# A change to a kernel

A Trainium2 kernel in Tile for eight cores. Each change is traced through the code before it is run; then its result is given, and at the end why.

## The inputs

From the reference program:

~~~python
D_MODEL = 2048
BATCH = 1
SEQ = 256
DEPTH = 1
D_MIX = D_MODEL
RET_HEADS = 8
RET_DK = 128
RET_DV = 128
RET_QK_WIDTH = RET_HEADS * RET_DK
RET_WIDTH = RET_HEADS * RET_DV
RET_CHUNK = 128
SWA_HEADS = 16
SWA_KV_HEADS = 2
SWA_HEAD_DIM = 64
SWA_WIDTH = SWA_HEADS * SWA_HEAD_DIM
SWA_KV_WIDTH = SWA_KV_HEADS * SWA_HEAD_DIM
WINDOW = 128
MEM_LEN = 256
XA_HEADS = 4
XA_HEAD_DIM = D_MODEL // XA_HEADS
D_FF = 5632
ROPE_THETA = 10000.0
EPS = 1e-6
IN_SIZES = [RET_QK_WIDTH, RET_QK_WIDTH, RET_WIDTH, RET_WIDTH, SWA_WIDTH, SWA_KV_WIDTH, SWA_KV_WIDTH]
IN_COLS = sum(IN_SIZES)
IN_SPLITS = [int(v) for v in np.cumsum(IN_SIZES)[:-1]]
kernel_name = "hymba_retention_swa_macaron_block"
_drawn_inputs = setup_float32
def setup_float32(seed: int = 0) -> dict:
    key = jax.random.key(0)
    ks = jax.random.split(key, 24)
    f32 = jnp.float32
    L, D = DEPTH, D_MODEL
    def w(k, shape, fan_in):
        return jax.random.normal(k, shape, f32) * (fan_in ** -0.5)
    def gain(k, shape):
        return 1.0 + 0.02 * jax.random.normal(k, shape, f32)
    return {
        "x": jax.random.normal(ks[0], (BATCH, SEQ, D), f32),
        "mem": jax.random.normal(ks[1], (BATCH, MEM_LEN, D), f32),
        "ffn1_norm": gain(ks[2], (L, D)),
        "ffn1_w_gate": w(ks[3], (L, D, D_FF), D),
        "ffn1_w_up": w(ks[4], (L, D, D_FF), D),
        "ffn1_w_down": w(ks[5], (L, D_FF, D), D_FF),
        "mix_norm": gain(ks[6], (L, D)),
        "w_in": w(ks[7], (L, D, IN_COLS), D),
        "ret_gn_gain": gain(ks[8], (L, RET_WIDTH)),
        "swa_sinks": 0.5 * jax.random.normal(ks[9], (L, SWA_HEADS), f32),
        "w_out": w(ks[10], (L, D_MIX, D), D_MIX),
        "xa_norm": gain(ks[11], (L, D)),
        "mem_norm": gain(ks[12], (L, D)),
        "xa_wq": w(ks[13], (L, D, D), D),
        "xa_wkv": w(ks[14], (L, D, 2 * D), D),
        "xa_wo": w(ks[15], (L, D, D), D),
        "ffn2_norm": gain(ks[16], (L, D)),
        "ffn2_w_gate": w(ks[17], (L, D, D_FF), D),
        "ffn2_w_up": w(ks[18], (L, D, D_FF), D),
        "ffn2_w_down": w(ks[19], (L, D_FF, D), D_FF),
        "final_norm": gain(ks[20], (D,)),
    }
def setup_float32(seed=0):
    import zlib
    import numpy as np
    out = dict(_drawn_inputs(seed))
    spreads = {}
    factors = {'ffn1_norm': 5.414,
     'mix_norm': 3.41,
     'ret_gn_gain': 7.801,
     'swa_sinks': 62.656,
     'xa_norm': 8.0,
     'mem_norm': 8.0,
     'ffn2_norm': 7.964,
     'final_norm': 8.242}
    for name, (base, spread) in spreads.items():
        noise = np.random.default_rng([zlib.crc32(name.encode()), seed]).standard_normal(out[name].shape)
        drawn = base * np.exp(spread * noise) if base else spread * noise
        out[name] = __import__('jax').numpy.asarray(drawn.astype(out[name].dtype))
    for name, factor in factors.items():
        out[name] = (out[name] * factor).astype(out[name].dtype)
    return out
def setup_inputs():
    return {k: jnp.asarray(v).astype(jnp.bfloat16) for k, v in setup_float32(0).items()}
~~~

## The kernel

This version passes the check below. Parts that the changes do not touch are left out, as marked.

~~~python
import numpy as np
import ml_dtypes
from concourse import mybir
import concourse.bass as bass
from concourse.expressions import smin
from concourse.replica_groups import get_cc_xor_peer_info
G8 = [list(range(8))]
G2 = [[0, 1], [2, 3], [4, 5], [6, 7]]
BF = mybir.dt.bfloat16
F16 = mybir.dt.float16
F32 = mybir.dt.float32
U16 = mybir.dt.uint16
AF = mybir.ActivationFunctionType
ALU = mybir.AluOpType
AX = mybir.AxisListType
ET = mybir.EngineType
EPS = 1e-6
DUMP = None
def input_shard_spec():
    A = ("core_a", "core_b", "hbm")
    return {
        "ffn1_w_gate": (None, None, A),
# ... lines 23 to 37 left out
def make_tables():
    d = np.arange(128)
    pos = np.arange(256, dtype=np.float32)
    def rope_tab(dim):
# ... lines 42 to 46 left out
        return np.tile(cc, (128 // dim, 1)), np.tile(ss, (128 // dim, 1))
# ... lines 48 to 80 left out
def kernel(tc, ins, outs):
# ... lines 82 to 89 left out
    def dump(name, ap):
        if DUMP is not None:
            DUMP(name, ap)
    SYNC = mybir.DependencyInfo(mybir.DependencyClass.Sync, mybir.DependencyReason.DATA)
    clk = dict(pe=0.0, dve=0.0, act=0.0, pool=0.0, dma=0.0)
# ... lines 95 to 97 left out
    LAT = dict(pe=0.2, dve=0.13, act=0.13, pool=0.15)
    def ready(x):
        return rdy.get(x.tensor.name, 0.0)
    def account(e, outs_, ins_, cost):
        t = max([clk[e]] + [ready(x) for x in ins_]) + cost
        clk[e] = t
        for o in outs_:
            rdy[o.tensor.name] = t + LAT[e]
    class Eng:
        def __init__(self, name, eng):
            self.name, self.eng = name, eng
# ... lines 109 to 125 left out
    V, S, P = Eng("dve", nc.vector), Eng("act", nc.scalar), Eng("pool", nc.gpsimd)
    def mm(o, lhsT, rhs, start=True, stop=True):
        account("pe", [o], [lhsT, rhs], o.free_size() * (0.00052 if lhsT.dtype != F32 else 0.0021))
        pe_last[0] = nc.tensor.matmul(o, lhsT, rhs, start=start, stop=stop)
    def tr(o, src, eye):
        account("pe", [o], [src], o.free_size() * (0.00052 if src.dtype != F32 else 0.0021))
        pe_last[0] = nc.tensor.transpose(o, src, eye)
    def exchanged(stream, moves):
        sig = max(clk["pool"], arrived.get(stream, 0.0))
        clk["pool"] = sig + 0.2
        for ds, ss, us in moves:
            t = max([clk["pool"], sig + 1.2] + [ready(x) for x in ss])
            clk["pool"] = t + 0.1
            end = max(clk["dma"], t + 0.4) + us
            clk["dma"] = max(clk["dma"], clk["pe"]) + us
            for d in ds:
                rdy[d.tensor.name] = end + 0.9
            arrived[stream] = end + 0.7
# ... lines 144 to 149 left out
    ):
        def ps(dt=F32, n=512, name="ps"):
            return pp.tile([128, n], dt, name=name, tag="ps")
        def at(shape, dt, name, tag=None, bufs=None):
            return ap.tile(list(shape), dt, name=name, tag=tag or name, bufs=bufs)
        def big(name, shape, dt):
            return at(shape, dt, name, "big8", 3)
        def s4(name, shape, dt):
            return at(shape, dt, name, "s4", 7)
        def hg4(name):
            return at((128, 16, 128), F16, name, "hg4", 4)
        def two(name, shape, dt):
            return at(shape, dt, name, "two", 2)
        def one(name, shape=(128, 256), dt=F32):
            return at(shape, dt, name, "one", 6)
        def half(name, shape=(128, 128), dt=F32):
            return at(shape, dt, name, "half", 12)
        def qtr(name, shape=(128, 128), dt=F16):
            return at(shape, dt, name, "qtr", 6)
        def col(name, n=2):
            return at((128, n), F32, name, "col", 32)
        xtok = big("xtok", [128, 2, 2048], BF)
        xv = ins["x"][0].rearrange("(t p) n -> p t n", p=128)
# ... lines 173 to 186 left out
        CROW = (0, 128, 320, 448, 576, 256)
        GOFF = (0, 128, 768, 896, 1024)
        UOFF = (1152, 1280, 384, 512, 640)
        SEGS = (("gate", 0, 320, 0), ("up", 256, 448, 320), ("gate", 320, 384, 768), ("up", 0, 256, 1152))
        def gu_tile(n):
            return [wp.tile([128, 4, 1408], BF, name=f"{n}_w{q}", tag="wgu", bufs=4) for q in range(4)]
        def gu_load(W, n, k0, kn, seg):
            nm, lo, wd, dst = SEGS[seg]
            v = ins[f"{n}_w_{nm}"][0].rearrange("(k p) n -> p k n", p=128)
            kk = k0 % 4
            return nc.sync.dma_start(out=W[k0 // 4][:, kk : kk + kn, dst : dst + wd], in_=v[:, k0 : k0 + kn, lo : lo + wd])
        def w8(name, shape=(128, 16, 256)):
            return wp.tile(list(shape), BF, name=name, tag="w8", bufs=7)
# ... lines 200 to 213 left out
        loads = []
        late = {}
        avail = {}
        def later(us, f):
            loads.append((us, f))
        win = [None] * 3
# ... lines 220 to 226 left out
        def ld_win(s, kc):
            if kc == 0:
                win[s] = w8(f"win{s}")
            late[f"win{s}{kc}"] = True
            return nc.sync.dma_start(out=win[s][:, 8 * kc : 8 * kc + 8], in_=wiv[:, 8 * kc : 8 * kc + 8, bass.ds(segoff[s], 256)])
# ... lines 232 to 242 left out
        later(0.4, lambda: nc.sync.dma_start(out=mask[:], in_=mask_d[:]))
        def ld(key, f):
            def go():
                late[key], ins_ = f()
                return ins_
            return go
        def ld_mtok():
            t = big("mtok", [128, 2, 2048], BF)
            return t, nc.sync.dma_start(out=t[:], in_=ins["mem"][0].rearrange("(t p) n -> p t n", p=128))
        def ld_wkv(i):
            t = w8(f"wkv{i}")
            return t, nc.sync.dma_start(out=t[:], in_=ins["xa_wkv"][0].rearrange("(k p) n -> p k n", p=128)[:, :, bass.ds(pid * 256 + 2048 * i, 256)])
        def ld_wout():
            t = w8("wout")
            return t, nc.sync.dma_start(out=t[:], in_=ins["w_out"][0].rearrange("(k p) n -> p k n", p=128))
        def ld_wq():
            t = w8("wq", (128, 8, 512))
            return t, nc.sync.dma_start(out=t[:], in_=ins["xa_wq"][0].rearrange("(k p) n -> p k n", p=128))
        wov = ins["xa_wo"][0].rearrange("(k p) (s m c) -> p k s m c", p=128, s=8, m=2)
        def ld_wo(k):
            late[f"wo{k}"] = True
            if k == 0:
                late["wo"] = w8("wo", (128, 4, 1024))
            return nc.sync.dma_start(out=late["wo"][:, k].rearrange("p (s c) -> p s c", s=8), in_=wov[:, k, :, bass.ds(mm_, 1), :].rearrange("p s m c -> p s (m c)"))
        def ld_gu2(q, sg):
            late[f"gu{q}{sg}"] = True
            if q == 0 and sg == 0:
                late["f2W"] = gu_tile("f2")
            return gu_load(late["f2W"], "ffn2", 4 * q, 4, sg)
        def ld_dn2(c):
            late[f"dn{c}"] = True
            if c % 2 == 0:
                late[f"f2d{c // 2}"] = w8(f"f2d{c // 2}", (128, 2, 8, 256))
            t = late[f"f2d{c // 2}"]
            v = ins["ffn2_w_down"][0].rearrange("(r x) n -> x r n", x=704)
            if c < 5:
                return nc.sync.dma_start(out=t[:, c % 2], in_=v[CROW[c] : CROW[c] + 128])
            return nc.sync.dma_start(out=t[0:64, 1], in_=v[256:320])
        def gu2(qs, sgs=range(4)):
            for q in qs:
                for sg in sgs:
                    later(1.2, lambda q=q, sg=sg: ld_gu2(q, sg))
        later(3.2, ld("wk", lambda: ld_wkv(0)))
        gu2((0, 1))
        later(3.2, ld("wv", lambda: ld_wkv(1)))
        later(3.2, ld("wq", ld_wq))
        later(3.2, ld("wout", ld_wout))
        for k in range(4):
            later(1.6, lambda k=k: ld_wo(k))
        gu2((2, 3))
        for c in range(6):
            later(1.6, lambda c=c: ld_dn2(c))
        def pump(force=None):
            while loads and clk["dma"] < clk["pe"] + 2.0:
                us, f = loads.pop(0)
                before = set(late)
                i = f()
                tc.add_manual_dep(i.ins, pe_last[0].ins.name, SYNC, reason="pace")
                clk["dma"] = max(clk["dma"], clk["pe"]) + us
                for key in set(late) - before:
                    avail[key] = clk["dma"] + 2.2
# ... lines 304 to 324 left out
        def diag(c, name):
            dg = half(name + "_dg")
            V.tensor_scalar(dg[:], eye32[:], c, None, ALU.mult)
            return dg
        def spread(cols, name):
            pb = ps()
            for i, c in enumerate(cols):
                mm(pb[:, i * 128 : i * 128 + 128], ones32[:], diag(c, name)[:])
            return pb
# ... lines 334 to 369 left out
        def x_spread(T):
            r, s = rx[T]
            pb = spread([r[:], s[:]], "x")
            rhox[T] = half("rhox")
            V.tensor_copy(rhox[T][:], pb[:, 0:128])
            sx[T] = at([128, 128], F32, f"sx{T}")
            V.tensor_copy(sx[T][:], pb[:, 128:256])
            px = ps(BF, 1024)
            for b in range(2):
                tr(px[:, b * 128 : b * 128 + 128], h0[T][:, b * 128 : b * 128 + 128], eyeb[:])
            h = at([128, 2, 128], F32, "h0", "hs", 4)
            V.tensor_copy(h[:].rearrange("p b t -> p (b t)"), px[:, 0:256])
            h0[T] = h
        GROUPS = ((0, 1), (2, 3), (4, 5))
        def ffn_mm(pt, W, hg, gi, k):
            Wk = W[k // 4][:, k % 4]
            st, sp_ = k == 0, k == 15
            if gi < 2:
                a, b = GROUPS[gi]
                offs = (GOFF[a], GOFF[b], UOFF[a], UOFF[b])
            else:
                offs = (GOFF[4], UOFF[4], 256)
            for i, o in enumerate(offs):
                mm(pt[:, i * 128 : i * 128 + 128], Wk[:, o : o + 128], hg[:, k, :], start=(st and i == 0), stop=(sp_ and i == len(offs) - 1))
        def glu_parts(pt, gi, rho):
            n = 2 if gi < 2 else 1
            def part(g, u, rg, ru, sl, dst):
                gs = one("gs")
                us = half("us", (128, 256), F16)
                th = half("th", (128, 256), F16)
                v = lambda t: t[sl, 0 : 128 * n].rearrange("p (a b) -> p a b", a=n)
                V.tensor_tensor(v(gs), g.rearrange("p (a b) -> p a b", a=n), rg, ALU.mult)
                S.activation(th[sl, 0 : 128 * n], gs[sl, 0 : 128 * n], AF.Tanh, scale=0.5)
                V.tensor_tensor(v(us), u.rearrange("p (a b) -> p a b", a=n), ru, ALU.mult)
                return th, gs, us, sl, n, dst
            hl = half(f"hid{gi}", (128, 256), F16)
            bc = lambda lo, hi, m: rho[lo:hi, None, :].to_broadcast([hi - lo, m, 128])
            full, low = slice(0, 128), slice(0, 64)
            if gi < 2:
                return hl, [part(pt[:, 0:256], pt[:, 256:512], bc(0, 128, 2), bc(0, 128, 2), full, hl[:])]
            return hl, [
                part(pt[:, 0:128], pt[:, 128:256], bc(0, 128, 1), bc(0, 128, 1), full, hl[:, 0:128]),
                part(pt[0:64, 256:384], pt[64:128, 256:384], bc(0, 64, 1), bc(64, 128, 1), low, hl[0:64, 128:256]),
            ]
        def glu_done(parts):
            for th, gs, us, sl, n, dst in parts:
                w = half("w", (128, 256), F16)
                V.scalar_tensor_tensor(w[sl, 0 : 128 * n], th[sl, 0 : 128 * n], 1.0, gs[sl, 0 : 128 * n], ALU.add, ALU.mult)
                V.tensor_tensor(dst, w[sl, 0 : 128 * n], us[sl, 0 : 128 * n], ALU.mult)
        def residual(po, h, name, factor):
            hn = at([128, 2, 128], F32, name, "hs", 4)
            V.scalar_tensor_tensor(hn[:].rearrange("p b t -> p (b t)"), po, factor, h[:].rearrange("p b t -> p (b t)"), ALU.mult, ALU.add)
            return hn
        def gather(pairs, us, stream):
            with tc.collective(replica_groups=G8, shared_outs=[d for d, _ in pairs], sems=len(pairs), stream=stream) as cc:
                for i, (d, s_) in enumerate(pairs):
                    inc = cc.remote_dma_broadcast_einops(d, s_, remote_sem=cc.sems[i], repeat="R p f -> S p R f")
                    cc.wait_inc(cc.sems[i], inc, acquire=[d])
            exchanged(stream, [([d], [s_], us / len(pairs)) for d, s_ in pairs])
        def alltoall(dst, src, us, stream):
            with tc.collective(replica_groups=G8, shared_outs=[dst], sems=1, stream=stream) as cc:
                inc = cc.remote_dma_broadcast_einops(dst, src, remote_sem=cc.sems[0], rearrange="R p S f -> S p R f")
                cc.wait_inc(cc.sems[0], inc, acquire=[dst])
            exchanged(stream, [([dst], [src], us)])
        def norm_loc(h, gain, T):
            loc = half("hgloc", (128, 2, 128), F16)
            for b in range(2):
                V.scalar_tensor_tensor(loc[:, b], h[:, b], gain[:, b : b + 1], sx[T][:], ALU.mult, ALU.mult)
            return loc, square(h)
        def norm_send(loc, sq, name, T):
            hg = hg4("hg_" + name)
            pr_ = ps()
            for b in range(2):
                mm(pr_[0:1, 0:128], onesb[:, 0:1], sq[:, b], start=(b == 0), stop=(b == 1))
            row = half("ssrow", (1, 128))
            V.tensor_copy(row[:], pr_[0:1, 0:128])
            rows = half("ssr", (8, 128))
            with tc.collective(replica_groups=G8, shared_outs=[hg[:], rows[:]], sems=2, stream=T) as cc:
                d = hg[:].rearrange("p (r b) t -> p r (b t)", b=2)
                inc = cc.remote_dma_broadcast_einops(d, loc[:].rearrange("p b t -> p (b t)"), remote_sem=cc.sems[0], repeat="R p f -> S p R f")
                inc2 = cc.remote_dma_broadcast_einops(rows[:], row[:], remote_sem=cc.sems[1], repeat="R p f -> S (R p) f")
                cc.wait_inc(cc.sems[0], inc, acquire=[hg[:]])
                cc.wait_inc(cc.sems[1], inc2, acquire=[rows[:]])
            exchanged(T, [([hg[:]], [loc[:]], 1.5), ([rows[:]], [row[:]], 0.2)])
            return hg, rows
        def square(h):
            sq = half("sq", (128, 2, 128), BF)
            S.activation(sq[:], h[:], AF.Square)
            return sq
        def rho_task(rows, name, T, spread_too, more=None):
            yield "pe", [rows]
            pc = ps()
            mm(pc[:, 0:1], rows[:], ones32[0:8, 0:1])
            r = rstd_col(pc[:, 0:1], "rs_" + name)
            yield "dve", [r]
            rho = col("rho_" + name, 1)
            V.tensor_tensor(rho[:], r[:], isx[T][:], ALU.mult)
            if more is not None:
                m = col("rhom_" + name, 1)
                V.tensor_scalar(m[:], rho[:], more, None, ALU.mult)
                shared[f"rhom_{name}{T}"] = m
            shared[f"rho_{name}{T}"] = rho
            if spread_too:
                dg = diag(rho[:], name)
                yield "pe", [dg]
                pb = ps()
                mm(pb[:, 0:128], ones32[:], dg[:])
                o = half(name + "_bc")
                V.tensor_copy(o[:], pb[:, 0:128])
                shared[f"rb_{name}{T}"] = o
# ... lines 480 to 497 left out
        for k in range(4, 8):
            for gi in range(3):
                ffn_mm(fp[0][gi], f1W, hgx[0], gi, k)
            if k >= 6:
                for kk in range(4 * k - 24, 4 * k - 20):
                    ffn_mm(fp[1][0], f1W, hgx[1], 0, kk)
        for k in range(8, 16):
            for gi in range(3):
                ffn_mm(fp[0][gi], f1W, hgx[0], gi, k)
            ffn_mm(fp[1][0], f1W, hgx[1], 0, k)
            if k >= 14:
                x_spread(k - 14)
        clk["dma"] = clk["pe"] + 1.0
        shared = {}
        bc2 = lambda t: t[:, None, :].to_broadcast([128, 2, 128])
        v2 = lambda t: t.rearrange("p (a b) -> p a b", a=2)
        def rope(direct, rotated, cosT, sinT, name):
            t1, t2 = one("t1"), one("t2")
            V.tensor_tensor(v2(t2[:]), v2(rotated), bc2(sinT), ALU.mult)
            V.tensor_tensor(v2(t1[:]), v2(direct), bc2(cosT), ALU.mult)
            dst = at([128, 2, 128], F16, name)
            V.tensor_tensor(dst[:].rearrange("p a b -> p (a b)"), t1[:], t2[:], ALU.add)
            return dst
        def tables(T):
            yield "dve", [f"rb_n1{T}"]
            rb = shared[f"rb_n1{T}"]
            tabs = []
            for i, src in enumerate((coss, sins, cosr, sinr)):
                tb = at([128, 128], F32, f"rtab{i}")
                V.tensor_tensor(tb[:], src[:, T * 128 : T * 128 + 128], rb[:], ALU.mult)
                tabs.append(tb)
                shared[f"tab{i}{T}"] = tb
        def swa(T):
            nb = T + 1
            nk = 128 * nb
            ko = 128 * (1 - T)
            yield "pe", [f"SQ{T}", f"SKV{T}", f"tab1{T}"]
            SQ, SKV, rho = shared[f"SQ{T}"], shared[f"SKV{T}"], shared[f"rho_n1{T}"]
            tabs = [shared[f"tab{i}{T}"] for i in range(2)]
            pt = ps()
            mm(pt[:, 0:128], eye16, SQ[:])
            mm(pt[:, 128:256], sel[:, 0:128], SKV[:, 0])
            mm(pt[:, 256:384], pswa, SQ[:])
            mm(pt[:, 384:512], sel[:, 128:256], SKV[:, 0])
            pv = ps()
            mm(pv[:, 0:64], SKV[:, 1], sel[:, 256:320])
            sqk = rope(pt[:, 0:256], pt[:, 256:512], tabs[0], tabs[1], f"sqk{T}")
            shared["skr", T] = sqk
            sv = at([128, 64], F16, f"sv{T}")
            V.tensor_scalar(sv[:], pv[:, 0:64], rho[:], None, ALU.mult)
            shared["sv", T] = sv
            sm = at((128, 2, 257), F32, "sm")
            V.tensor_copy(sm[:, :, nk], sinkb[:])
            yield "pe", [sqk]
            scs = []
            for h in range(2):
                sc = ps()
                hp = slice(64 * h, 64 * h + 64)
                for t in range(nb):
                    mm(sc[:, t * 128 : t * 128 + 128], sqk[hp, 0, :], shared["skr", t][hp, 1, :])
                scs.append(sc)
# ... lines 559 to 568 left out
            for h in range(2):
                S.activation(pe[:, h, 0 : nk + 1], sm[:, h, 0 : nk + 1], AF.Exp, bias=nmx[:, h : h + 1], accum_out=ls[:, h : h + 1])
            yield "dve", [ls]
            rl = col("rl")
            V.reciprocal(rl[:], ls[:])
            pn = one("pn", (128, 2, 256), F16)
            for h in range(2):
                V.tensor_scalar(pn[:, h, 0:nk], pe[:, h, 0:nk], rl[:, h : h + 1], None, ALU.mult)
            yield "pe", [pn]
            ptp = ps(F16, 1024)
            for h in range(2):
                for kb in range(nb):
                    i = h * nb + kb
                    tr(ptp[:, i * 128 : i * 128 + 128], pn[:, h, kb * 128 : kb * 128 + 128], eye16)
            pT = one("pT", (128, 4, 128), F16)
            V.tensor_copy(pT[:, 0 : 2 * nb].rearrange("p a b -> p (a b)"), ptp[:, 0 : 256 * nb])
            yield "pe", [pT]
            pso = ps()
            for h in range(2):
                for kb in range(nb):
                    mm(pso[64 * h : 64 * h + 64, 0:128], shared["sv", kb][:], pT[:, h * nb + kb, :], start=(kb == 0), stop=(kb == nb - 1))
            mswa = qtr("mswa")
# ... lines 591 to 594 left out
        def ret(T):
            nb = T + 1
            nk = 128 * nb
            yield "pe", [f"QK{T}", f"VG{T}", f"tab3{T}"]
            QK, VG, rho, rb = shared[f"QK{T}"], shared[f"VG{T}"], shared[f"rho_n1{T}"], shared[f"rb_n1{T}"]
            pt = ps()
            mm(pt[:, 0:256], prot, QK[:].rearrange("p a b -> p (a b)"))
            mm(pt[:, 256:384], VG[:, 0], cmat)
            qk = rope(QK[:].rearrange("p a b -> p (a b)"), pt[:, 0:256], shared[f"tab2{T}"], shared[f"tab3{T}"], f"qk{T}")
            shared["kr", T] = qk
            v_ = at([128, 128], F16, f"v{T}")
            V.tensor_scalar(v_[:], pt[:, 256:384], rho[:], None, ALU.mult)
            shared["v", T] = v_
            yield "pe", [qk]
            sc = ps()
            for t in range(nb):
                mm(sc[:, t * 128 : t * 128 + 128], shared["kr", t][:, 1], qk[:, 0])
            rp = half("rp", (128, 256), F16)
            V.tensor_tensor(rp[:, 0:nk], sc[:, 0:nk], dmt[:, 128 * T : 128 * T + nk], ALU.mult)
            yield "dve", []
            gr = half("gr")
            V.tensor_tensor(gr[:], VG[:, 1], rb[:], ALU.mult)
            gth = half("gth")
            S.activation(gth[:], gr[:], AF.Tanh, scale=0.5)
            yield "pe", [rp]
            pro = ps()
            for t in range(nb):
                mm(pro[:, 0:128], rp[:, t * 128 : t * 128 + 128], shared["v", t][:], start=(t == 0), stop=(t == nb - 1))
            osq = qtr("osq")
            vs = col("vs", 1)
            S.activation(osq[:], pro[:, 0:128], AF.Square, accum_out=vs[:])
            yield "dve", [vs]
            grs = rstd_col(vs[:], "grs", scale=1.0 / 128)
            yield "dve", [gth]
            gw = half("gw")
            V.scalar_tensor_tensor(gw[:], gth[:], 1.0, gr[:], ALU.add, ALU.mult)
            gw2 = half("gw2")
            V.tensor_scalar(gw2[:], gw[:], hgn[:], None, ALU.mult)
            yield "dve", [grs]
            on = qtr("on")
            V.tensor_scalar(on[:], pro[:, 0:128], grs[:], None, ALU.mult)
            yield "pe", [on]
            ptr = ps(F16, 1024)
            tr(ptr[:, 0:128], on[:], eye16)
            mret = qtr("mret")
            V.tensor_tensor(mret[:], ptr[:, 0:128], gw2[:], ALU.mult)
            m = two("mix_ret", [128, 8, 128], F16)
            gather([(m[:], mret[:])], 0.75, 2 + T)
            shared[f"mret{T}"] = m
        def exchange(T, raw0, raw12):
            sq_, skv_ = qtr("SQ"), half("SKV", (128, 2, 128), F16)
            qk_, vg_ = half("QK", (128, 2, 128), F16), half("VG", (128, 2, 128), F16)
            with tc.collective(replica_groups=G8, alternate_barrier_sems=True, stream=4 + T, shared_outs=[sq_[:], skv_[:], qk_[:], vg_[:]], sems=2) as cc:
                for arm in tc.SwitchCoreId([ET.Pool], n=128):
                    m = arm.logical % 2
                    for x in (1, 0):
                        to = get_cc_xor_peer_info(arm.logical, x)
                        b = m ^ x
                        def send(dst, src, sem):
                            cc.remote_dma(dst, src, remote_sem=sem, pid=to.peer_pid, routing_id=to.peer_routing_id, dma_engine_mask=to.peer_dma_mask)
                        if m == 0:
                            send(sq_[:], raw0[:, b], cc.sems[0])
                            send(qk_[:], raw12[:, b], cc.sems[1])
                        else:
                            send(skv_[:], raw0[:], cc.sems[0])
                            send(vg_[:], raw12[:, b], cc.sems[1])
                cc.wait_inc(cc.sems[0], 32, acquire=[sq_[:], skv_[:]])
                cc.wait_inc(cc.sems[1], 32, acquire=[qk_[:], vg_[:]])
            exchanged(4 + T, [([sq_[:], skv_[:], qk_[:], vg_[:]], [raw0[:], raw12[:]], 0.8)])
            shared[f"SQ{T}"], shared[f"SKV{T}"], shared[f"QK{T}"], shared[f"VG{T}"] = sq_, skv_, qk_, vg_
        def chain(T):
            p = 2 * T
            if T == 1:
                for gi in (1, 2):
                    for k4 in range(0, 16, 8):
                        for k in range(k4, k4 + 8):
                            ffn_mm(fp[1][gi], f1W, hgx[1], gi, k)
                        yield "pe", []
            hl = []
            for gi in range(3):
                h, pr_ = glu_parts(fp[T][gi], gi, rhox[T])
                yield "dve", [pr_[-1][0]]
                glu_done(pr_)
                hl.append(h)
                if gi < 2:
                    yield "dve", [fp[T][gi + 1]]
            xs = s4("dxs", [128, 16, 128], F16)
            xr = s4("dxr", [128, 8, 256], F16)
            for q in range(4):
                yield "pe", hl
                po = ps(name="po")
                for c in range(6):
                    np_ = 128 if c < 5 else 64
                    for j in range(4):
                        n = (4 * q + j) * 128
                        w = f1d[c // 2][0:np_, c % 2, n : n + 128]
                        mm(po[:, j * 128 : j * 128 + 128], w, hl[c // 2][0:np_, (c % 2) * 128 : (c % 2) * 128 + 128], start=(c == 0 and j == 0), stop=(c == 5 and j == 3))
                dst = xs[:, 4 * q : 4 * q + 4].rearrange("p a b -> p (a b)")
                if q % 2 == 0:
                    V.tensor_scalar(dst, po[:], 0.25, None, ALU.mult)
                else:
                    S.activation(dst, po[:], AF.Copy, scale=0.25)
            alltoall(xr[:], xs[:].rearrange("p (s b) t -> p s (b t)", b=2), 1.5, T)
            yield "pe", [xr]
            po = ps(name="po")
            for r in range(8):
                mm(po[:, 0:256], eyeb[:], xr[:, r], start=(r == 0), stop=(r == 7))
            h1 = residual(po[:, 0:256], h0[T], "h1", 1.0)
            loc, sq = norm_loc(h1, g_own["mix"], T)
            yield "pe", [sq]
            hg1, rows = norm_send(loc, sq, "n1", T)
            yield [(rho_task(rows, "n1", T, True), p), (tables(T), p)]
            pa, pbk = ps(), ps()
            raw0 = half("raw0", (128, 2, 128), F16)
            raw12 = one("raw12", (128, 2, 2, 128), F16)
            for b in range(2):
                yield "pe", [hg1, "win01"]
                for k in range(16):
                    mm(pa[:, b * 128 : b * 128 + 128], win[0][:, k, b * 128 : b * 128 + 128], hg1[:, k, :], start=(k == 0), stop=(k == 15))
# ... lines 714 to 716 left out
                    yield "pe", [f"win{1 + s}1"]
                    i = 2 * b + s
                    for k in range(16):
                        mm(pbk[:, i * 128 : i * 128 + 128], win[1 + s][:, k, b * 128 : b * 128 + 128], hg1[:, k, :], start=(k == 0), stop=(k == 15))
            S.activation(raw12[:].rearrange("p b s t -> p (b s t)"), pbk[:], AF.Copy)
            exchange(T, raw0, raw12)
            yield [(swa(T), p), (ret(T), p)]
            wout = None
            po = None
            for s, key in ((0, f"mret{T}"), (1, f"mswa{T}")):
                yield "pe", [key, "wout"]
                if s == 0:
                    wout = late["wout"]
                    po = ps(name="po")
                m = shared[key]
                for r in range(8):
                    for b in range(2):
                        mm(po[:, b * 128 : b * 128 + 128], wout[:, s * 8 + r, b * 128 : b * 128 + 128], m[:, r], start=(s == 0 and r == 0 and b == 0), stop=(s == 1 and r == 7 and b == 1))
            h2 = residual(po[:, 0:256], h1, "h2", 1.0)
            loc, sq = norm_loc(h2, g_own["xa"], T)
            yield "pe", [sq]
            hg2, rows = norm_send(loc, sq, "n2", T)
            yield [(rho_task(rows, "n2", T, False, 512.0 ** -0.5), p)]
            yield "pe", [hg2, "Af"]
            Af = shared["Af"]
            sc = ps()
            for k in range(16):
                mm(sc[:, 0:256], hg2[:, k], Af[:, k], start=(k == 0), stop=(k == 15))
            yield "dve", [sc]
            mx = col("xmx", 1)
            V.tensor_reduce(mx[:], sc[:, 0:256], AX.X, ALU.max)
            yield "dve", [mx, f"rhom_n2{T}"]
            rhoc = shared[f"rhom_n2{T}"]
            nmx = col("xnmx", 1)
# ... lines 751 to 769 left out
            for q in range(2):
                pt = ps()
                for j in range(4):
                    S_ = 4 * q + j
                    for mb in range(2):
                        mm(pt[:, j * 128 : j * 128 + 128], Bl[:, mb, S_ * 128 : S_ * 128 + 128], pT[:, mb], start=(mb == 0), stop=(mb == 1))
                dst = xs[:, 4 * q : 4 * q + 4].rearrange("p a b -> p (a b)")
                if q == 0:
                    V.tensor_copy(dst, pt[:])
                else:
                    S.activation(dst, pt[:], AF.Copy)
            alltoall(xr[:], xs[:], 0.8, T)
            yield "pe", [xr]
            po = ps(name="po")
            for b in range(2):
                for hh in range(4):
                    mm(po[:, b * 128 : b * 128 + 128], eyeb[:], xr[:, 2 * hh + b], start=(hh == 0), stop=(hh == 3))
            h3 = residual(po[:, 0:256], h2, "h3", 1.0)
            loc, sq = norm_loc(h3, g_own["ffn2"], T)
            yield "pe", [sq]
            hg3, rows = norm_send(loc, sq, "n3", T)
            yield [(rho_task(rows, "n3", T, True), p)]
            hida = []
            for gi in range(3):
                for k8 in range(0, 16, 8):
                    yield "pe", [hg3, "gu33"]
                    if k8 == 0:
                        f2W = late["f2W"]
                        pt = ps(name="fps")
                    for k in range(k8, k8 + 8):
                        ffn_mm(pt, f2W, hg3, gi, k)
                hd = s4(f"hida{gi}", [128, 8, 256], F16)
                hida.append(hd)
                yield [(glu2(pt, gi, T, hd), p)]
            po = None
            for c in range(6):
                yield "pe", [f"hida{c // 2}{T}", "dn5"]
                if c == 0:
                    po = ps(name="po")
                for r in range(8):
                    for b in range(2):
                        np_ = 128 if c < 5 else 64
                        wsrc = late[f"f2d{c // 2}"][0:np_, c % 2, r, b * 128 : b * 128 + 128]
                        rhs = hida[c // 2][0:np_, r, (c % 2) * 128 : (c % 2) * 128 + 128]
                        mm(po[:, b * 128 : b * 128 + 128], wsrc, rhs, start=(c == 0 and r == 0 and b == 0), stop=(c == 5 and r == 7 and b == 1))
            h4 = residual(po[:, 0:256], h3, "h4", 0.25)
            yall = big(f"yall{T}", [128, 8, 258], U16)
            nc.gpsimd.memset(yall[:], 0)
            loc, sq = norm_loc(h4, g_own["final"], T)
            yield "pe", [sq]
            yt = ps(F16, 1024)
            for b in range(2):
                tr(yt[:, b * 128 : b * 128 + 128], loc[:, b], eye16)
# ... lines 823 to 845 left out
            for i, eng in enumerate((nc.sync, nc.scalar)):
                V.tensor_scalar(yo[:, 4 * i : 4 * i + 4], yall[:, 4 * i : 4 * i + 4, 0:256].bitcast(F16), rho[:], None, ALU.mult)
                eng.dma_start(out=out[0, T * 128 : T * 128 + 128, 1024 * i : 1024 * i + 1024], in_=yo[:, 4 * i : 4 * i + 4].rearrange("p r c -> p (r c)"))
        def glu2(pt, gi, T, hd):
            yield "dve", [pt, f"rb_n3{T}"]
            hl, parts = glu_parts(pt, gi, shared[f"rb_n3{T}"])
            yield "dve", [parts[-1][0]]
            glu_done(parts)
            if gi < 2:
                gather([(hd[:], hl[:])], 1.5, T if gi == 0 else 2 + T)
            else:
                gather([(hd[:, :, 0:128], hl[:, 0:128]), (hd[0:64, :, 128:256], hl[0:64, 128:256])], 1.1, T)
            shared[f"hida{gi}{T}"] = hd
        def memory():
# ... lines 860 to 881 left out
            for q in range(8):
# ... lines 883 to 887 left out
                        mm(pt[:, o : o + 128], mtok[:, t, (2 * q + k) * 128 : (2 * q + k) * 128 + 128], dg[t][:], start=(k + t == 0), stop=(k + t == 2))
                if q % 2 == 0:
                    V.tensor_tensor(hgm[:, 2 * q : 2 * q + 2, :], pt[:].rearrange("p (k t) -> p k t", k=2), gT[:, 2 * q : 2 * q + 2, None].to_broadcast([128, 2, 256]), ALU.mult)
                else:
                    for k in range(2):
                        S.activation(hgm[:, 2 * q + k, :], pt[:, 256 * k : 256 * k + 256], AF.Copy, scale=gT[:, 2 * q + k : 2 * q + k + 1])
            kvl = two("kvl", [128, 2, 2, 256], F16)
            kvf = s4("kvf", [128, 2, 4, 256], F16)
            for i, key in enumerate(("wk", "wv")):
                pt = None
                for b in range(2):
                    for k8 in range(0, 16, 8):
                        yield "pe", [hgm, key]
                        if pt is None:
                            pt = ps()
                        for k in range(k8, k8 + 8):
                            mm(pt[:, b * 256 : b * 256 + 256], late[key][:, k, b * 128 : b * 128 + 128], hgm[:, k, :], start=(k == 0), stop=(k == 15))
                S.activation(kvl[:, i].rearrange("p b t -> p (b t)"), pt[:], AF.Copy)
            pair_exchange(kvf, [kvl[:, 0], kvl[:, 1]], lambda m, i: kvf[:, i, 2 * m : 2 * m + 2])
            wqT = None
            for e in range(4):
                yield "pe", ["wq"]
                if wqT is None:
                    wqT = big("wqT", [128, 4, 1024], BF)
                pt = ps(BF, 1024)
                for k in range(8):
                    tr(pt[:, k * 128 : k * 128 + 128], late["wq"][:, k, e * 128 : e * 128 + 128], eyeb[:])
                V.tensor_copy(wqT[:, e, 0:512], pt[:, 0:512])
                S.activation(wqT[:, e, 512:1024], pt[:, 512:1024], AF.Copy)
            Al = s4("Al", [128, 8, 256], F16)
            Af = big("Af", [128, 16, 256], F16)
            for k2 in range(4):
                yield "pe", [kvf, wqT]
                pt = ps()
                for kk in range(2):
                    k = 2 * k2 + kk
                    for e in range(4):
                        mm(pt[:, kk * 256 : kk * 256 + 256], wqT[:, e, k * 128 : k * 128 + 128], kvf[:, 0, e], start=(e == 0), stop=(e == 3))
                S.activation(Al[:, 2 * k2 : 2 * k2 + 2].rearrange("p a b -> p (a b)"), pt[:], AF.Copy)
            pair_exchange(Af, [Al[:]], lambda m, i: Af[:, 8 * m : 8 * m + 8])
            shared["Af"] = Af
            Bl = s4("Bl", [128, 2, 1024], F16)
            for mb in range(2):
                for nb in range(2):
                    yield "pe", ["wo3"]
                    pt = ps()
                    for e in range(4):
                        mm(pt[:], kvf[:, 1, e, mb * 128 : mb * 128 + 128], late["wo"][:, e, nb * 512 : nb * 512 + 512], start=(e == 0), stop=(e == 3))
                    S.activation(Bl[:, mb, nb * 512 : nb * 512 + 512], pt[:], AF.Copy)
            shared["Bl"] = Bl
        def pair_exchange(dst, locs, slot):
            with tc.collective(replica_groups=G8, alternate_barrier_sems=True, stream=6, shared_outs=[dst[:]], sems=1) as cc:
                for arm in tc.SwitchCoreId([ET.Pool], n=128):
                    m = arm.logical % 2
                    for x in (1, 0):
                        to = get_cc_xor_peer_info(arm.logical, x)
                        for i, l in enumerate(locs):
                            cc.remote_dma(slot(m, i), l, remote_sem=cc.sems[0], pid=to.peer_pid, routing_id=to.peer_routing_id, dma_engine_mask=to.peer_dma_mask)
                cc.wait_inc(cc.sems[0], 32 * len(locs), acquire=[dst[:]])
            exchanged(6, [([dst[:]], locs, 1.5)])
        class Task:
            def __init__(self, gen, prio):
                self.gen, self.prio, self.eng, self.need = gen, prio, "pe", []
                self.name = gen.__name__
            def start(self):
                t = clk[self.eng]
                for x in self.need:
                    if isinstance(x, str):
                        if x in shared:
                            t = max(t, ready(shared[x][:]))
                        elif x in avail:
                            t = max(t, avail[x])
                        else:
                            return None
                    else:
                        t = max(t, ready(x[:]))
                return t
        tasks = [Task(chain(0), 0), Task(chain(1), 2), Task(memory(), 1)]
        while tasks:
            pump()
            cand = [(st + 0.15 * t.prio, i) for i, t in enumerate(tasks) for st in [t.start()] if st is not None]
            if not cand:
                clk["pe"] += 0.5
                continue
            t = tasks[min(cand)[1]]
            n0, t0 = pe_last[0], t.start()
            try:
                y = next(t.gen)
                while isinstance(y, list):
                    tasks += [Task(g, p) for g, p in y]
                    for k in tasks[-len(y):]:
                        k.eng, k.need = next(k.gen)
                    y = next(t.gen)
                t.eng, t.need = y
            except StopIteration:
                tasks.remove(t)
            if DUMP is not None and pe_last[0] is not n0:
                DUMP(("seg", t.prio, t.name, t0, clk["pe"], pe_last[0].ins.name))
        while loads:
            clk["dma"] = clk["pe"]
            pump()
~~~

## The check

Each version is built for the chip and then run in the instruction-level simulator with its race detector on. The run must end, and the outputs must be finite and agree with the reference within bounds. A version can fail by a data race, a semaphore race, a deadlock, NaN or inf, wrong values, a read of memory that it has not written, or a refusal by the build. The simulator fills memory that was never written with NaN and refuses most reads of bytes that still belong to an earlier tile. Tile gives a tile its slot at its first write; tiles of one tag take their slots in the order in which the code first writes them, while other ready work may be reordered; a deadlock over slots is found when the kernel is built.

## Change 1, to the kernel above

~~~diff
--- before.py
+++ after.py
@@ -284,8 +284,8 @@
                     later(1.2, lambda q=q, sg=sg: ld_gu2(q, sg))
         later(3.2, ld("wk", lambda: ld_wkv(0)))
         gu2((0, 1))
+        later(3.2, ld("wq", ld_wq))
         later(3.2, ld("wv", lambda: ld_wkv(1)))
-        later(3.2, ld("wq", ld_wq))
         later(3.2, ld("wout", ld_wout))
         for k in range(4):
             later(1.6, lambda k=k: ld_wo(k))
@@ -509,6 +509,7 @@
                 x_spread(k - 14)
         clk["dma"] = clk["pe"] + 1.0
         shared = {}
+        left = {0: 80.0, 1: 84.0, 2: 75.0}
         bc2 = lambda t: t[:, None, :].to_broadcast([128, 2, 128])
         v2 = lambda t: t.rearrange("p (a b) -> p a b", a=2)
         def rope(direct, rotated, cosT, sinT, name):
@@ -663,13 +664,14 @@
             exchanged(4 + T, [([sq_[:], skv_[:], qk_[:], vg_[:]], [raw0[:], raw12[:]], 0.8)])
             shared[f"SQ{T}"], shared[f"SKV{T}"], shared[f"QK{T}"], shared[f"VG{T}"] = sq_, skv_, qk_, vg_
         def chain(T):
-            p = 2 * T
+            p = T
             if T == 1:
                 for gi in (1, 2):
                     for k4 in range(0, 16, 8):
                         for k in range(k4, k4 + 8):
                             ffn_mm(fp[1][gi], f1W, hgx[1], gi, k)
                         yield "pe", []
+            left[T] = 80.0
             hl = []
             for gi in range(3):
                 h, pr_ = glu_parts(fp[T][gi], gi, rhox[T])
@@ -695,6 +697,7 @@
                 else:
                     S.activation(dst, po[:], AF.Copy, scale=0.25)
             alltoall(xr[:], xs[:].rearrange("p (s b) t -> p s (b t)", b=2), 1.5, T)
+            left[T] = 68.0
             yield "pe", [xr]
             po = ps(name="po")
             for r in range(8):
@@ -704,6 +707,7 @@
             yield "pe", [sq]
             hg1, rows = norm_send(loc, sq, "n1", T)
             yield [(rho_task(rows, "n1", T, True), p), (tables(T), p)]
+            left[T] = 63.0
             pa, pbk = ps(), ps()
             raw0 = half("raw0", (128, 2, 128), F16)
             raw12 = one("raw12", (128, 2, 2, 128), F16)
@@ -720,12 +724,14 @@
                         mm(pbk[:, i * 128 : i * 128 + 128], win[1 + s][:, k, b * 128 : b * 128 + 128], hg1[:, k, :], start=(k == 0), stop=(k == 15))
             S.activation(raw12[:].rearrange("p b s t -> p (b s t)"), pbk[:], AF.Copy)
             exchange(T, raw0, raw12)
+            left[T] = 56.0
             yield [(swa(T), p), (ret(T), p)]
             wout = None
             po = None
             for s, key in ((0, f"mret{T}"), (1, f"mswa{T}")):
                 yield "pe", [key, "wout"]
                 if s == 0:
+                    left[T] = 44.0
                     wout = late["wout"]
                     po = ps(name="po")
                 m = shared[key]
@@ -738,6 +744,7 @@
             hg2, rows = norm_send(loc, sq, "n2", T)
             yield [(rho_task(rows, "n2", T, False, 512.0 ** -0.5), p)]
             yield "pe", [hg2, "Af"]
+            left[T] = 38.0
             Af = shared["Af"]
             sc = ps()
             for k in range(16):
@@ -779,6 +786,7 @@
                 else:
                     S.activation(dst, pt[:], AF.Copy)
             alltoall(xr[:], xs[:], 0.8, T)
+            left[T] = 31.0
             yield "pe", [xr]
             po = ps(name="po")
             for b in range(2):
@@ -789,6 +797,7 @@
             yield "pe", [sq]
             hg3, rows = norm_send(loc, sq, "n3", T)
             yield [(rho_task(rows, "n3", T, True), p)]
+            left[T] = 27.0
             hida = []
             for gi in range(3):
                 for k8 in range(0, 16, 8):
@@ -801,6 +810,7 @@
                 hd = s4(f"hida{gi}", [128, 8, 256], F16)
                 hida.append(hd)
                 yield [(glu2(pt, gi, T, hd), p)]
+            left[T] = 15.0
             po = None
             for c in range(6):
                 yield "pe", [f"hida{c // 2}{T}", "dn5"]
@@ -813,6 +823,7 @@
                         rhs = hida[c // 2][0:np_, r, (c % 2) * 128 : (c % 2) * 128 + 128]
                         mm(po[:, b * 128 : b * 128 + 128], wsrc, rhs, start=(c == 0 and r == 0 and b == 0), stop=(c == 5 and r == 7 and b == 1))
             h4 = residual(po[:, 0:256], h3, "h4", 0.25)
+            left[T] = 6.0
             yall = big(f"yall{T}", [128, 8, 258], U16)
             nc.gpsimd.memset(yall[:], 0)
             loc, sq = norm_loc(h4, g_own["final"], T)
@@ -891,9 +902,10 @@
                 else:
                     for k in range(2):
                         S.activation(hgm[:, 2 * q + k, :], pt[:, 256 * k : 256 * k + 256], AF.Copy, scale=gT[:, 2 * q + k : 2 * q + k + 1])
+            left[2] = 66.0
             kvl = two("kvl", [128, 2, 2, 256], F16)
-            kvf = s4("kvf", [128, 2, 4, 256], F16)
-            for i, key in enumerate(("wk", "wv")):
+            kf, vf = (s4(n, (128, 4, 256), F16) for n in ("kf", "vf"))
+            def project(i, key):
                 pt = None
                 for b in range(2):
                     for k8 in range(0, 16, 8):
@@ -903,7 +915,9 @@
                         for k in range(k8, k8 + 8):
                             mm(pt[:, b * 256 : b * 256 + 256], late[key][:, k, b * 128 : b * 128 + 128], hgm[:, k, :], start=(k == 0), stop=(k == 15))
                 S.activation(kvl[:, i].rearrange("p b t -> p (b t)"), pt[:], AF.Copy)
-            pair_exchange(kvf, [kvl[:, 0], kvl[:, 1]], lambda m, i: kvf[:, i, 2 * m : 2 * m + 2])
+            yield from project(0, "wk")
+            pair_exchange(kf, [kvl[:, 0]], lambda m, i: kf[:, 2 * m : 2 * m + 2])
+            left[2] = 58.0
             wqT = None
             for e in range(4):
                 yield "pe", ["wq"]
@@ -914,25 +928,30 @@
                     tr(pt[:, k * 128 : k * 128 + 128], late["wq"][:, k, e * 128 : e * 128 + 128], eyeb[:])
                 V.tensor_copy(wqT[:, e, 0:512], pt[:, 0:512])
                 S.activation(wqT[:, e, 512:1024], pt[:, 512:1024], AF.Copy)
+            left[2] = 54.0
+            yield from project(1, "wv")
+            pair_exchange(vf, [kvl[:, 1]], lambda m, i: vf[:, 2 * m : 2 * m + 2])
+            left[2] = 48.0
             Al = s4("Al", [128, 8, 256], F16)
             Af = big("Af", [128, 16, 256], F16)
             for k2 in range(4):
-                yield "pe", [kvf, wqT]
+                yield "pe", [kf, wqT]
                 pt = ps()
                 for kk in range(2):
                     k = 2 * k2 + kk
                     for e in range(4):
-                        mm(pt[:, kk * 256 : kk * 256 + 256], wqT[:, e, k * 128 : k * 128 + 128], kvf[:, 0, e], start=(e == 0), stop=(e == 3))
+                        mm(pt[:, kk * 256 : kk * 256 + 256], wqT[:, e, k * 128 : k * 128 + 128], kf[:, e], start=(e == 0), stop=(e == 3))
                 S.activation(Al[:, 2 * k2 : 2 * k2 + 2].rearrange("p a b -> p (a b)"), pt[:], AF.Copy)
             pair_exchange(Af, [Al[:]], lambda m, i: Af[:, 8 * m : 8 * m + 8])
             shared["Af"] = Af
+            left[2] = 40.0
             Bl = s4("Bl", [128, 2, 1024], F16)
             for mb in range(2):
                 for nb in range(2):
                     yield "pe", ["wo3"]
                     pt = ps()
                     for e in range(4):
-                        mm(pt[:], kvf[:, 1, e, mb * 128 : mb * 128 + 128], late["wo"][:, e, nb * 512 : nb * 512 + 512], start=(e == 0), stop=(e == 3))
+                        mm(pt[:], vf[:, e, mb * 128 : mb * 128 + 128], late["wo"][:, e, nb * 512 : nb * 512 + 512], start=(e == 0), stop=(e == 3))
                     S.activation(Bl[:, mb, nb * 512 : nb * 512 + 512], pt[:], AF.Copy)
             shared["Bl"] = Bl
         def pair_exchange(dst, locs, slot):
@@ -944,7 +963,7 @@
                         for i, l in enumerate(locs):
                             cc.remote_dma(slot(m, i), l, remote_sem=cc.sems[0], pid=to.peer_pid, routing_id=to.peer_routing_id, dma_engine_mask=to.peer_dma_mask)
                 cc.wait_inc(cc.sems[0], 32 * len(locs), acquire=[dst[:]])
-            exchanged(6, [([dst[:]], locs, 1.5)])
+            exchanged(6, [([dst[:]], locs, 0.75 * len(locs) if len(locs[0].shape) > 3 else 1.0)])
         class Task:
             def __init__(self, gen, prio):
                 self.gen, self.prio, self.eng, self.need = gen, prio, "pe", []
@@ -962,10 +981,10 @@
                     else:
                         t = max(t, ready(x[:]))
                 return t
-        tasks = [Task(chain(0), 0), Task(chain(1), 2), Task(memory(), 1)]
+        tasks = [Task(chain(0), 0), Task(chain(1), 1), Task(memory(), 2)]
         while tasks:
             pump()
-            cand = [(st + 0.15 * t.prio, i) for i, t in enumerate(tasks) for st in [t.start()] if st is not None]
+            cand = [(st - 0.02 * left[t.prio], i) for i, t in enumerate(tasks) for st in [t.start()] if st is not None]
             if not cand:
                 clk["pe"] += 0.5
                 continue
@@ -983,6 +1002,6 @@
                 tasks.remove(t)
             if DUMP is not None and pe_last[0] is not n0:
                 DUMP(("seg", t.prio, t.name, t0, clk["pe"], pe_last[0].ins.name))
-        while loads:
-            clk["dma"] = clk["pe"]
-            pump()
+        assert not loads
+        if DUMP is not None:
+            print("MODEL END", clk)
~~~

### Trace

1. Hunks in order.
   - The load list moves `wq` ahead of `wv` (tag `w8`, 7 slots).
   - A `left` dict is added, keyed 0, 1, 2, and set at stages of `chain` and `memory`.
   - `p = T` replaces `2 * T`.
   - `kvf` (one `s4` tile) becomes `kf` and `vf` (two `s4` tiles).
   - The projection loop becomes the generator `project`.
   - One pair exchange becomes two, so stream 6 carries three.
   - `wv` is projected after the `wqT` transposes.
   - The modelled exchange cost changes.
   - Task priorities and the candidate score change.
   - The trailing load loop becomes `assert not loads`.

2. Are the `left` keys complete? The score reads `left[t.prio]`. The top tasks have prio 0, 1, 2, and subtasks get `p = T`, so 0 or 1. `left = {0: 80.0, 1: 84.0, 2: 75.0}` precedes every task. No KeyError, and the numbers only order the trace.

3. Can `assert not loads` fire? The printed list ends with `for c in range(6): later(1.6, lambda c=c: ld_dn2(c))`. `pump` pops from the front, and each chain yields `"dn5"`, whose `start()` returns None until `avail` holds it. When `dn5` is issued, every printed load has been popped. If nothing is startable, `clk["pe"] += 0.5` lets `pump` go on. It closes for the printed list.

4. Shapes of the new exchange. `kvl` is [128,2,2,256], so `kvl[:, 0]` is [128,2,256]. `kf[:, 2 * m : 2 * m + 2]` is [128,2,256]. For m=0 it fills 0:2, for m=1 it fills 2:4. The x loop sends to the peer and to itself, so each core receives both halves and all four e rows are written. `cc.wait_inc(cc.sems[0], 32 * len(locs), ...)` is now 32: two arrivals of 16, which agrees with two sends per receiver. The old call had two locs and waited for 64.

5. Readers of the split tiles. Al reads `kf[:, e]`, e=0..3, as [128,256] moving data; formerly `kvf[:, 0, e]`. Bl reads `vf[:, e, mb*128 : ...]`, a [128,128] stationary operand; formerly `kvf[:, 1, e, ...]`. kf comes from `project(0,"wk")`, vf from `project(1,"wv")`, so the values map one to one. The Bl loop yields only on `"wo3"`, which sets the traced order; vf's exchange is traced earlier, and `acquire=[dst[:]]` gives the dependency Tile tracks.

6. Is a buffer overwritten while sent? `kvl[:, 0]` is being read by the first exchange while `S.activation(kvl[:, i]...)` with i=1 writes bytes 1024 to 2047 per partition. The sent half is bytes 0 to 1023. Disjoint, no hazard.

7. `project` creates `pt` per call, with first write at its first matmul. Within b=0 columns 0:256 start at k=0; b=1 starts columns 256:512 after b=0 has stopped. The b=1 start clears the bank's bits, but the b=0 group is complete and its data stays. Closed.

8. Three collectives on stream 6 with `alternate_barrier_sems=True`: does the third, using the first's barrier semaphore again, meet leftover signals? Each wait needs its peer's send, which needs the group's barrier. If signals alternate between two semaphores, a core reaching the third has passed the second, which all cores must have entered. Streams 0 and 1 carry far more collectives each. How the builder places ready signals is not printed, and the Trainium skill does not say; nothing printed shows a fault.

9. Tag `s4`, 7 slots. In order: dxs and dxr for T=0 and 1 (four), kf, vf, Al make seven; Bl is the eighth and needs a slot freed by kf, dead after Al, or by a dx tile, which ends at the h1 sum without needing Bl. The cross-attention buffers come later, partly in left-out lines. If they are `s4`, vf, Al, Bl plus two pairs is seven, with kf dead after Al. During the second FFN, Bl plus one pair plus three hida is six. No slot cycle follows.

10. Tag `two`, 2 slots. `kvl` now lives until the second exchange, longer than before, and `mix_ret` uses the same tag. If the swa mix also does (left out), chain 0's second mix waits for kvl. kvl's release needs the wv load, the memory PE work and the second exchange that sends it; none of these needs a mix tile directly. In the model the loads from wk to wv alone put wv near 22 us after the pump starts; the loads queued before wk, partly left out, come on top. Suspicion weakened.

11. Tag `w8`, 7 slots: three f1d (assumed), three win, wk. The next tile is now wq, formerly wv. If its slot is an f1d slot, the load waits for chain(1)'s down products. A cycle would need the `wqT` transposes' `ps` tile to be traced before a chain(1) `po` tile: first writes of tag `ps` keep code order, so `po` would wait for the transposes, which wait for the wq load. When are they traced? Loads from wk to wq: 3.2 + 8·1.2 + 3.2 = 16 us, plus 1.0 and 2.2, near 19 us at the least, since the loads queued before wk come on top.

12. Chain(1) by then: initial score credit 0.02·84 = 1.68 against 1.60 and 1.50, so its gi=1,2 products (about 4.3 + 3.2 us) are traced first. Both chains' downs are about 6.4 us each, with credit 1.60 against memory's 1.32 or 1.16. That sums to about 20 us of PE, and chains win ties. The old scoring charged chain(1) 0.30 and memory 0.15 and had wv in this very slot. The new scoring moves chain(1) earlier, which reduces the danger; exact interleaving depends on left-out parts.

13. Does wqT collide with hgm? `wqT` is `big`, 3 slots. xtok and mtok are done before; hgm (its allocation is left out) now lives through the wv projection. If hgm is `big`, wqT takes xtok's slot and Af takes mtok's, so hgm need not be released first.

14. Closer-running chains on `half` (12): SKV, QK, VG twice is six, n1_bc two, then gr, gth and gw; holders release through work already traced. `ps`: six fp tiles early leave two banks for short tiles; later pa, pbk twice plus one memory tile is five. No cycle found.

15. Operands remain matmul, activation and DMA forms already legal for their engines, and space does not grow, as the tag slots are unchanged.

16. Weighing: no certain fault was found. The riskiest new access is the wq load into a reused `w8` slot ahead of the transposes; what closes it is the score `st - 0.02 * left[t.prio]` with `left[T] = 80.0`, which traces chain(1)'s downs first. The remaining danger is a slot deadlock in the changed interleaving. The forecast is a pass.

Verdict before the run: it passes the check (chance of passing: 69 in 100).

### Result

The version deadlocked.

~~~text
concourse.bass_interp.DeadlockException: Deadlock detected!
Tile us_741 (needed by I-745, InstTensorTensor from kernel.py::112) is waiting for a slot of tag 'half' of pool 'act' (bufs=12); all of that tag's slots are held by hid0_675, hid0_695, hid1_685, hid1_710, rhox_515, th_720, th_726, th_736, th_742, us_719, us_725, us_735.
If the tiles on a line above must be live at the same time, raise bufs= for their tag or give some of them another tag.
Core 0, ins I-747, InstTensorScalarPtr from kernel.py::112 deadlocked waiting for instruction I-745, InstTensorTensor from kernel.py::112 to start in instruction I-747
Core 0, ins I-748, InstTensorTensor from kernel.py::112 deadlocked waiting for instruction I-747, InstTensorScalarPtr from kernel.py::112 to complete in instruction I-748
Core 0, ins I-759, InstTensorTensor from concourse/kernels/
~~~

## Trying a fix

The message puts twelve tiles in tag `half` (bufs=12) and `us_741` waiting. Eight are the `us` and `th` of both chains' gi=2 GLUs, `us_741` included; with `hid0` and `hid1` of both chains and one `rhox` that makes 13. `chain` yields between `glu_parts` and `glu_done`, so a second chain's two parts can be traced before the first's `glu_done`. `p = T`, the `left` credits and the new score now run the chains side by side. I-747, the next `glu_done`'s first instruction, would lead to freeing `th` and `us`, but stands behind I-745. The tail is cut. A repair must keep one GLU's temporaries from waiting on another's. Removing that yield needs no space, unlike more slots. `glu2` has the same yield and is mended.

~~~diff
--- before.py
+++ after.py
@@ -676,5 +676,4 @@
             for gi in range(3):
                 h, pr_ = glu_parts(fp[T][gi], gi, rhox[T])
-                yield "dve", [pr_[-1][0]]
                 glu_done(pr_)
                 hl.append(h)
@@ -861,5 +860,4 @@
             yield "dve", [pt, f"rb_n3{T}"]
             hl, parts = glu_parts(pt, gi, shared[f"rb_n3{T}"])
-            yield "dve", [parts[-1][0]]
             glu_done(parts)
             if gi < 2:
~~~

Each GLU now frees its temporaries before another starts. The second chain's gi=2 finds three `hid` tiles of the first chain, two of its own and `rhox`: six, ten with two `us` and two `th`. `rhox` ends before `w` and `hid2` come, so the peak is eleven of twelve. Space is unchanged and the arithmetic is the same. The traced order shifts, so a slot cycle in `w8`, `ps` or another tag could still appear. A pass is more likely. Chance of passing: 71 in 100.

The patched version deadlocked.

~~~text
concourse.bass_interp.DeadlockException: Deadlock detected!
Tile sm_3162 (needed by I-3163, InstTensorCopy from kernel.py::112) is waiting for a slot of tag 'sm' (without tag= or offset=, a tile's tag is its name) of pool 'act' (bufs=1); all of that tag's slots are held by sm_2823.
If the tiles on a line above must be live at the same time, raise bufs= for their tag or give some of them another tag.
Core 0, ins I-3170, InstTensorTensor from kernel.py::112 deadlocked waiting for instruction I-3163, InstTensorCopy from kernel.py::112 to start in instruction I-3170
Core 0, ins I-3171, InstTensorTensor from kernel.py::112 deadlocked waiting for instruction I-3170, InstTensorTensor from kernel.py::112 to start in instruction I-3171
Core 0, ins I-3467, InstMatmult from kernel.py::129 deadlocked waiting for instruction I-3173, InstTensorTensor from kernel.py::112 to complete in instruction I-3467
[cut]
~~~

### A second try, on top of the first

The message names no `half` tile: the first fault is gone and one it hid shows. `sm` has one slot. `swa` writes it with `V.tensor_copy(sm[:, :, nk], sinkb[:])` before two printed yields' worth of work ends, and last reads it in the `AF.Exp` lines. `p = T` and the new score trace the second chain's `swa` before the first's `AF.Exp`. I-3163 thus waits for `sm_2823`, I-3170 and I-3171 wait behind it, and matmul I-3467 needs I-3173. The rest is cut. Each chain needs its own slot. A second `sm` slot costs space; `s4` has wider tiles and likely room. Its last printed users count six beside two `sm`: `kf`, `vf`, `Al`, `Bl` included. `pe`, likely single too, lives across `yield "dve", [ls]`, which goes.

~~~diff
--- before.py
+++ after.py
@@ -548,5 +548,5 @@
             V.tensor_scalar(sv[:], pv[:, 0:64], rho[:], None, ALU.mult)
             shared["sv", T] = sv
-            sm = at((128, 2, 257), F32, "sm")
+            sm = s4("sm", (128, 2, 257), F32)
             V.tensor_copy(sm[:, :, nk], sinkb[:])
             yield "pe", [sqk]
@@ -570,5 +570,4 @@
             for h in range(2):
                 S.activation(pe[:, h, 0 : nk + 1], sm[:, h, 0 : nk + 1], AF.Exp, bias=nmx[:, h : h + 1], accum_out=ls[:, h : h + 1])
-            yield "dve", [ls]
             rl = col("rl")
             V.reciprocal(rl[:], ls[:])
~~~

Both `sm` tiles can be live, 2056 bytes each in 4096-byte slots, so space stays the same. One `sm` beside the other chain's `dxs` and `dxr` and memory's four tiles makes seven of seven; two `sm` with memory's four make six. The traced order up to I-3163 does not move. The risk is another single-slot tile or `s4` user in left-out lines, or a later cycle between the close chains. A pass is somewhat more likely. Chance of passing: 60 in 100.

The patched version passed the check.

The pass confirms both slot faults gone for the check; the patched version was not run on a chip. It cures them, giving up the interleaving at three yields, with every score kept. Dropping `yield "dve", [ls]` rested on a guess at the left-out `pe` line; no run tested it alone, nor the `glu2` hunk. "two printed yields' worth" is false: only `yield "pe", [sqk]` is printed between write and exponentials. "so space stays the same" is not exact either: the one slot of the old `sm` tag goes, so space falls. The count of `s4` passed over the `hida` tiles and rested on lines left out, so it is the run that shows room there. `rtab{i}` is another name that both chains use with no tag or `bufs`; in the order traced it did not deadlock.

## Why change 1 failed

Tile gives a tag's slots in code order of first writes. A first write that finds every slot held deadlocks when the work that would free one must itself wait behind that write. This decides both faults: one shared tag with too many holders, and one tile name used by both chains with a single slot. In the first, `glu_done` begins by writing `w`, itself a `half` tile, so I-747 must follow I-745. In the second, the way from I-3467 back to the reads that free `sm_2823` lies in the cut tail and is inferred. Before the change, `0.15 * t.prio` held chain 1 back by 0.30, which likely kept the chains apart; the slot counts were no larger.

On a chip. The build stops while the instructions are being ordered, so no program exists and nothing reaches a chip.

The trace in hindsight. Step 14 went wrong. It counted `half` for "SKV, QK, VG twice is six, n1_bc two" and the gate tiles, never for `glu_parts` and `glu_done` in the first FFN. So its "holders release through work already traced" and "No cycle found" were false for `half`: the reads that free `th` and `us` were traced after the write of `us_741`.

Step 12 saw the chains drawn together and called it a gain: "moves chain(1) earlier, which reduces the danger". It weighed the `wq` load and did not ask which tiles two chains in step hold at once, at the yield between `glu_parts` and `glu_done` or across the yields of `swa`.

Steps 9 to 11, 13 and 14 counted shared tags only. They passed over tiles that both chains make under one name with no tag, such as `sm`, which the second run showed.

Step 2's "the numbers only order the trace" is true but was passed over as harmless, though that order is what assigns slots. Step 16 closed the `wq` load on a score, which does not bound any tag's peak, and left the slot deadlock that it named uncounted. The patched version bounds what a chain holds across a yield in the GLUs, and gives `sm` a tag with room for both chains.

To carry over. When a change alters the scores that interleave generators sharing a tag, add up, at each `yield` between a tile's first write and its release, what all generators can hold at once, and compare it with `bufs`. Include the tile that the releasing step itself must first obtain, and count a tile name with no tag as a tag of its own. A sum above `bufs` is a deadlock only where the work that frees a slot must wait behind the write that needs one.
